# A change to a kernel

A Trainium2 kernel in Tile. Each change is traced through the code before it is run; then its result is given, and at the end why.

## The inputs

From the reference program:

~~~python
D_MODEL = 1024
BATCH = 1
SEQ = 256
DEPTH = 1
SSD_EXPAND = 2
SSD_D_INNER = SSD_EXPAND * D_MODEL
SSD_HEAD_DIM = 64
SSD_N_HEADS = SSD_D_INNER // SSD_HEAD_DIM
SSD_N_GROUPS = 4
SSD_HEADS_PER_GROUP = SSD_N_HEADS // SSD_N_GROUPS
SSD_D_STATE = 128
SSD_CONV_WIDTH = 4
SSD_CONV_DIM = SSD_D_INNER + 2 * SSD_N_GROUPS * SSD_D_STATE
DT_MIN = 0.001
DT_MAX = 0.1
A_MIN = 1.0
A_MAX = 16.0
RET_N_HEADS = 8
RET_QK_HEAD_DIM = D_MODEL // RET_N_HEADS
RET_V_HEAD_DIM = 2 * RET_QK_HEAD_DIM
RET_QK_DIM = RET_N_HEADS * RET_QK_HEAD_DIM
RET_V_DIM = RET_N_HEADS * RET_V_HEAD_DIM
ROPE_BASE = 10000.0
MAX_POS_OFFSET = 4096
CHUNK = 128
FFN_DIM = 2816
FFN_RESIDUAL_WEIGHT = 0.5
N_MOD = 9
EPS = 1e-6
MIX_IN_SIZES = (SSD_D_INNER, SSD_CONV_DIM, SSD_N_HEADS, RET_QK_DIM, RET_QK_DIM,
                RET_V_DIM, RET_V_DIM, D_MODEL, D_MODEL)
MIX_IN_DIM = sum(MIX_IN_SIZES)
kernel_name = "hybrid_ssd_retention_macaron_adaln"
~~~

The reference program's inputs, by name, type and shape:

~~~text
x: float32 [1, 256, 1024]
c: float32 [1, 1024]
positions: int32 [1, 256]
ada_w: float32 [1, 1024, 9216]
ada_b: float32 [1, 9216]
norm_ffn1_w: float32 [1, 1024]
ffn1_w_in: float32 [1, 1024, 5632]
ffn1_w_out: float32 [1, 2816, 1024]
norm_mix_w: float32 [1, 1024]
mix_w_in: float32 [1, 1024, 13344]
mix_gate_b: float32 [1, 2048]
ssd_conv_w: float32 [1, 4, 3072]
ssd_conv_b: float32 [1, 3072]
ssd_dt_bias: float32 [1, 32]
ssd_a_log: float32 [1, 32]
ssd_d: float32 [1, 32]
ssd_norm_w: float32 [1, 2048]
ret_norm_w: float32 [1, 2048]
w_br_ssd: float32 [1, 2048, 1024]
w_br_ret: float32 [1, 2048, 1024]
mix_w_out: float32 [1, 1024, 1024]
norm_ffn2_w: float32 [1, 1024]
ffn2_w_in: float32 [1, 1024, 5632]
ffn2_w_out: float32 [1, 2816, 1024]
norm_final_w: float32 [1024]
~~~

## The kernel

This version passes the check below. Parts that the changes do not touch are left out, as marked.

~~~python
import math
from contextlib import ExitStack
import contextlib
import numpy as np
import concourse.bacc as bacc
import concourse.bass as bass
import concourse.tile as tile
from concourse import mybir
from concourse._compat import with_exitstack
from concourse.bass_utils import run_bass_kernel_spmd
F32 = mybir.dt.float32
F32R = mybir.dt.float32r
I32 = mybir.dt.int32
AF = mybir.ActivationFunctionType
ALU = mybir.AluOpType
P = 128
T = 256
D = 1024
KD = D // P
FFN = 2816
NF = FFN // P
DI = 2048
NH = 32
EPS = 1e-6
N_MOD = 9
C_Z, C_XS, C_B, C_C, C_DT = 0, 2048, 4096, 4608, 5120
C_Q, C_K, C_V, C_G, C_GS, C_GR = 5152, 6176, 7200, 9248, 11296, 12320
MIX_IN = 13344
V_N1, V_N2, V_N3, V_AB = 0, 8, 16, 24
V_CW, V_CB = 96, 192
V_GB, V_SN, V_RN = 216, 232, 248
V_DS, V_DTB, V_AL = 264, 280, 312
N_VEC = 344
U_ROW = 320
HALVES_AT = {"still": (6, 1056), "alike": (48, 1072)}
K_TRI, K_M = 0, 128
K_INV, K_SGN = 256, 257
N_CONST = 258
H_ID, H_N1, H_AB = KD * T, KD * T + P, KD * T + P + KD
N_HEAD = H_AB + 2 * KD
STAGE_BUFS = 4
HALF_BUFS = 4
SLOTS = 17
WIDE_BUFS = 5
F1 = 8
ORDER = (
# ... lines 47 to 57 left out
def constants():
    c = np.zeros((P, N_CONST), np.float32)
    i = np.arange(P)
    c[:, K_TRI:K_TRI + P] = i[:, None] <= i[None, :]
    c[:, K_M:K_M + P] = 1.0 / D
    c[:, K_INV] = 10000.0 ** (-(i % 64) / 64.0)
    c[:, K_SGN] = np.where(i < 64, -1.0, 1.0)
    lg = np.log1p(-np.exp2(-5.0 - np.arange(8)))
    rel = np.arange(T)[None, :] - i[:, None]
    dm = np.where(rel >= 0, np.exp(lg[:, None, None] * np.maximum(rel, 0)), 0.0) * P ** -0.5
    dm = np.ascontiguousarray(dm.transpose(1, 0, 2).reshape(P, 8 * T)).astype(np.float32)
    return c, dm
@with_exitstack
def layer(ctx: ExitStack, tc: tile.TileContext, a, out, packing):
    nc = tc.nc
    pe, act, dve = nc.tensor, nc.scalar, nc.vector
    cst = ctx.enter_context(tc.tile_pool(name="cst", bufs=1))
    wp = ctx.enter_context(tc.tile_pool(name="wp", bufs=1))
    sp = ctx.enter_context(tc.tile_pool(name="sp", bufs=1))
    dp = ctx.enter_context(tc.tile_pool(name="dp", bufs=1, space=bass.MemoryType.DRAM))
    pp = ctx.enter_context(tc.tile_pool(name="pp", bufs=4, space=bass.MemoryType.PSUM))
    pm = ctx.enter_context(tc.tile_pool(name="pm", bufs=4, space=bass.MemoryType.PSUM))
    for tag, n, bufs in (("am", KD, 2), ("g", KD, 2), ("eb", 4, 1), ("gap", 8, 1)):
        sp.tile([P, n], F32, tag=tag, name=tag, bufs=bufs)
    uid = [0]
    def nm(s):
        uid[0] += 1
        return f"{s}_{uid[0]}"
    def proj_ps():
        return pp.tile([P, 2, T], F32, tag="proj", name=nm("proj"))
    def misc_ps():
        return pm.tile([P, 512], F32, tag="misc", name=nm("misc"))
    def stage():
        return wp.tile([P, 2048], F32, tag="wst", name=nm("wst"), bufs=STAGE_BUFS)
    used = {}
    def fetch(st, w, lay):
        n, at_ = st.shape[1], used.get(w, 0)
        used[w] = at_ + P * n
        packing.append((w, at_, n, lay))
        nc.sync.dma_start(st, a[w][at_:at_ + P * n].rearrange("(p n) -> p n", p=P))
    def load(w, r0, nk, c0, ncol):
        st = stage()[:, :nk * ncol]
        fetch(st, w, lambda m: m[r0:r0 + nk * P, c0:c0 + ncol].reshape(nk, P, ncol)
              .transpose(1, 0, 2))
        return st.rearrange("p (k n) -> p k n", k=nk)
    def weight_halves(kind="still"):
        t = wp.tile([P, 2048 + 64], F32R, tag="wh", name=nm("wh"), bufs=HALF_BUFS)
        return tuple(t[:, at_:at_ + 1024] for at_ in HALVES_AT[kind])
    def half(v, kind="still"):
        nk, n = v.shape[1], v.shape[2]
        hi, lo = weight_halves(kind)
        hi = hi[:, :nk * n].rearrange("p (k n) -> p k n", k=nk)
        lo = lo[:, :nk * n].rearrange("p (k n) -> p k n", k=nk)
        act.copy(hi, v)
        dve.tensor_tensor(lo, v, hi.bitcast(F32), ALU.subtract)
        return hi, lo
    def split_into(hi, lo, src):
        cast = act.copy(hi, src).ins
        return cast, dve.tensor_tensor(lo, src, hi.bitcast(F32), ALU.subtract).ins
    def mm3(o, l, r, first, last, skip=False, turned=False):
        if turned:
            pe.matmul(o, l[1], r[0], start=False, stop=False, skip_group_check=skip)
            pe.matmul(o, l[0], r[0], start=False, stop=False, skip_group_check=skip)
            pe.matmul(o, l[0], r[1], start=False, stop=False, skip_group_check=skip)
            return
        pe.matmul(o, l[0], r[0], start=first, stop=False, skip_group_check=skip)
        pe.matmul(o, l[0], r[1], start=False, stop=False, skip_group_check=skip)
        pe.matmul(o, l[1], r[0], start=False, stop=last, skip_group_check=skip)
    def at(pair, *idx):
        return pair[0][idx], pair[1][idx]
    def wide_at(u, kt):
        return u[2][:, kt, :], u[3][:, kt, :]
    al = slice(None)
    k = cst.tile([P, N_CONST], F32, name="k")
    head = cst.tile([P, N_HEAD], F32, name="head")
    h = head[:, :KD * T].rearrange("p (f t) -> p f t", f=KD)
    ident = head[:, H_ID:H_ID + P]
    triu = k[:, K_TRI:K_TRI + P]
    mean_m = k[:, K_M:K_M + P]
    dve.memset(head[:, :1], 0.0)
    ones = cst.tile([P, P], F32, name="ones")
    dve.memset(ones, 1.0)
    epsc = cst.tile([P, 1], F32, name="epsc")
    dve.memset(epsc, EPS)
    phase = {"load": None, "uses": []}
    def table(name):
        ins = act.preload_act_table_set(name).ins
        for u_ in phase["uses"]:
            tc.add_manual_dep(ins, u_.name, mybir.DependencyInfo(
                mybir.DependencyClass.NoSync, mybir.DependencyReason.DATA), reason="table order")
        phase.update(load=ins, uses=[])
    def lookup(*args, **kw):
        with tc.issue_after(phase["load"]):
            phase["uses"].append(act.activation(*args, **kw).ins)
    col = cst.tile([P, N_VEC], F32, name="col")
    cb = cst.tile([P, D], F32, name="cb")
    raw = cst.tile([P, N_MOD, KD], F32, name="raw")
    modc = cst.tile([P, N_MOD, KD], F32, name="modc")
    rope_c = cst.tile([P, T], F32, name="ropec")
    rope_s = cst.tile([P, T], F32, name="ropes")
    def ada_dots(st, j, f0):
        for i in range(st.shape[1]):
            dve.scalar_tensor_tensor(st[:, i, :], st[:, i, :], 1.0, cb, ALU.mult, ALU.mult,
                                     accum_out=raw[:, j, f0 + i:f0 + i + 1])
    def ada_rows(st, j, f0):
        n = st.shape[1] // D
        fetch(st, "ada_w", lambda m: m[:, j * D + f0 * P:j * D + (f0 + n) * P].T
              .reshape(n, P, D).transpose(1, 0, 2))
        return st.rearrange("p (f k) -> p f k", f=n)
    ada_room = [stage]
    def ada_piece(j, k2):
        ada_dots(ada_rows(ada_room[0](), j, 2 * k2), j, 2 * k2)
        if k2 == KD // 2 - 1:
            dve.tensor_tensor(modc[:, j, :], raw[:, j, :],
                              col[:, V_AB + j * KD:V_AB + (j + 1) * KD], ALU.add)
    ada_todo = [(j, k2) for j in (2, 4, 3, 5, 7, 6, 8) for k2 in range(KD // 2)]
    def ada_next(*which):
        if ada_todo and (not which or ada_todo[0][0] in which):
            ada_piece(*ada_todo.pop(0))
    def rstd(parts, mean):
        ps = misc_ps()
        for i, s in enumerate(parts):
            pe.matmul(ps[:, :T], mean, s, start=i == 0, stop=i == len(parts) - 1)
        rs = sp.tile([P, T], F32, tag="rs", name=nm("rs"), bufs=2)
        t = sp.tile([P, T], F32, tag="rt", name=nm("rt"), bufs=2)
# ... lines 183 to 189 left out
    def new_u():
        full = [sp.tile([P, KD, U_ROW], F32R, tag=n, name=nm(n), bufs=1) for n in ("uh", "ul")]
        return tuple(t[:, :, :T] for t in full) + tuple(t[:, :, :T + 2] for t in full)
    def u_tile(u, f, t, jsh):
        sh = modc[:, jsh, f:f + 1]
        act.activation(u[0][:, f, :], t, AF.Identity, bias=sh)
        dve.scalar_tensor_tensor(u[1][:, f, :], t, sh, u[0][:, f, :].bitcast(F32),
                                 ALU.add, ALU.subtract)
    sums = []
    def square_add(f):
        if f == 0:
            sums[:] = [sp.tile([P, T], F32, tag="ssum", name=nm("ssum"), bufs=1)]
            act.activation(sums[0], h[:, f, :], AF.Square)
            return
        sq = sp.tile([P, T], F32, tag="sq", name=nm("sq"), bufs=2)
        act.activation(sq, h[:, f, :], AF.Square)
        if f < KD - 1:
            dve.tensor_tensor(sums[0], sums[0], sq, ALU.add)
        else:
            sums.append(sq)
    def scale_col(vn, jsc):
        am = sp.tile([P, KD], F32, tag="am", name=nm("am"), bufs=2)
        dve.scalar_tensor_tensor(am, modc[:, jsc, :], 1.0, col[:, vn:vn + KD], ALU.add, ALU.mult)
        return am
    ready = []
    def modulated(ha, u, jsh, w, cols, at_kt=(1, 1), c_next=None):
        rs = []
        ps = early_project(w, cols, u, at_kt, lambda: rs.append(rstd(sums, mean_m)))
        rs = rs[0]
        if c_next is not None:
            st = load(w, 0, KD, c_next, 256)
            ready.append(half(st[:, :, :P]))
        for f in range(KD):
            t = ha(f)
            dve.tensor_tensor(t, t, rs, ALU.mult)
            u_tile(u, f, t, jsh)
        if c_next is not None:
            ready.append(half(st[:, :, P:]))
        b = sp.tile([P, 4], F32, tag="eb", name=nm("eb"), bufs=1)
# ... lines 229 to 232 left out
    def early_project(w, cols, u, at_kt, between):
        sts = [load(w, 0, KD, c0, 256) for c0 in cols]
        ps = [proj_ps().rearrange("p f t -> p (f t)") for _ in range(2)]
        ps += [misc_ps() for _ in range(2)]
        for kh in range(2):
            hv = [half(st[:, 4 * kh:4 * kh + 4, :]) for st in sts]
            for kk in range(4):
                kt = 4 * kh + kk
                for i in range(2):
                    if (kt, i) == at_kt:
                        between()
                    for f in range(2):
                        mm3(ps[2 * i + f][:, :T + 2], at(hv[i], al, kk, slice(f * P, (f + 1) * P)),
                            wide_at(u, kt), kt == 0, kt == KD - 1)
        return ps
    def pair_halves(w, c0):
        st = load(w, 0, KD, c0, 256)
        return [half(st[:, :, f * P:(f + 1) * P]) for f in range(2)]
    def pair_project(w, c0, u, ready=None):
        st = None if ready else load(w, 0, KD, c0, 256)
        ps = proj_ps()
        for f in range(2):
            hv = ready[f] if ready else half(st[:, :, f * P:(f + 1) * P])
            for kt in range(KD):
                mm3(ps[:, f, :], at(hv, al, kt), at(u, al, kt), kt == 0, kt == KD - 1,
                    turned=kt == 4)
        return ps
    def swiglu(fp, pg, pu, ah, alo, f0):
        n = pg.shape[1]
        s = fp.tile([P, 2, T], F32, tag="s", name=nm("s"), bufs=2)[:, :n, :]
        lookup(s, pg, AF.Silu)
        dve.tensor_tensor(s, s, pu, ALU.mult)
        return split_into(ah[:, f0:f0 + n, :], alo[:, f0:f0 + n, :], s)[1]
    def residual(jg, factor, am, ha, u, jsh):
        g = sp.tile([P, KD], F32, tag="g", name=nm("g"), bufs=2)
        dve.tensor_scalar(g, modc[:, jg, :], factor, None, ALU.mult)
        def shift():
            split_into(u[2][:, :, T:], u[3][:, :, T:],
                       modc[:, jsh, :].unsqueeze(2).broadcast_to([P, KD, 2]))
        def done(f, ps):
            if f == KD - 2:
                shift()
            dve.scalar_tensor_tensor(h[:, f, :], ps, g[:, f:f + 1], h[:, f, :], ALU.mult, ALU.add)
            square_add(f)
            act.activation(ha(f), h[:, f, :], AF.Copy, scale=am[:, f:f + 1])
            act.activation(u[0][:, f, :], h[:, f, :], AF.Copy, scale=am[:, f:f + 1])
            dve.tensor_tensor(u[1][:, f, :], ha(f), u[0][:, f, :].bitcast(F32), ALU.subtract)
        return done
    def contract(w, nk, acts, done, each=lambda: None):
        for f2 in range(KD // 2):
            ps = [proj_ps(), proj_ps()]
            for k0 in range(0, nk, 8):
                kn = min(8, nk - k0)
                st = load(w, k0 * P, kn, f2 * 256, 256)
                halved = {}
                last = kn if f2 or nk > 8 else 6
                todo = [(f, range(last)) for f in range(2)] + [(f, range(last, kn)) for f in range(2)]
                for f, kts in todo if last < kn else todo[:2]:
                    if f not in halved:
                        halved[f] = half(st[:, :, f * P:(f + 1) * P])
                    for kt in kts:
                        mm3(ps[f][:, 0, :], at(halved[f], al, kt), acts(k0 + kt),
                            k0 + kt == 0, k0 + kt == nk - 1, turned=kt == 4)
                    if k0 + kn == nk and kn - 1 in kts:
                        done(f2 * 2 + f, ps[f][:, 0, :])
                each()
    w1 = "ffn1_w_in"
    with (tc.tile_pool(name="ep", bufs=1) as ep,
          tc.manual_schedule(engines={e.engine for e in (pe, act, dve, nc.sync)})):
        table("silu_and_others")
        crow = ep.tile([1, D], F32, name="crow")
        nc.sync.dma_start(crow, a["c"])
        for queue, c0, c1 in ((act, 0, 4 * T), (nc.sync, 4 * T, N_HEAD)):
            queue.dma_start(head[:, c0:c1], a["head"][:, c0:c1])
        sts, wst = [], []
        def block(kt):
            ada, w = ep.tile([P, 2 * D], F32, tag="ada", name=nm("ada"), bufs=4), stage()
            def rows(i):
                return ada_rows(ada[:, i * D:(i + 1) * D], 1 - i, kt)
            def cols(*js):
                fetch(w[:, js[0] * F1 * P:(js[-1] + 1) * F1 * P], w1, lambda m: np.stack(
                    [m[kt * P:(kt + 1) * P, j * FFN:j * FFN + F1 * P] for j in js], axis=1))
            scale = rows(0)
            if kt == 1:
                cols(0)
            shift = rows(1)
            for js in ((0,), (1,)) if kt == 0 else ((1,),) if kt == 1 else ((0, 1),):
                cols(*js)
            sts.append((scale, shift))
            wst.append(w.rearrange("p (j n) -> p j n", j=2))
        def warm(n):
            ps = misc_ps()
            for i in range(n):
                pe.matmul(ps[:, :P], ones, ones, start=True, stop=True)
        for kt in range(3):
            block(kt)
        mean1 = ep.tile([P, P], F32, name="mean1")
        dve.memset(mean1, 1.0 / D)
        bn1 = ep.tile([P, KD], F32, name="bn1")
        cps, stat = [misc_ps() for _ in range(2)], misc_ps()
        for q in range(2):
            pe.matmul(cps[q], ones[0:1, :], crow[:, q * 512:(q + 1) * 512], start=True, stop=True)
        for i in range(2):
            f0 = 4 * i
            sq = ep.tile([P, 4, T], F32, tag="sq2", name=nm("sq2"), bufs=2)
# ... lines 338 to 346 left out
            for f in range(2 - i):
                for tt in range(2):
                    pe.matmul(stat[:, tt * P:(tt + 1) * P], sq[:, f, tt * P:(tt + 1) * P], mean1,
                              start=i == f == tt == 0, stop=i == tt == 1, skip_group_check=True)
        warm(1)
        u = new_u()
        am = sp.tile([P, KD], F32, tag="am", name=nm("am"), bufs=2)
        def halves(kt):
            return tuple(zip(*[weight_halves() for _ in range(2)]))
        def highs(kt, hw, j):
            act.copy(hw[0][j], wst[kt][:, j, :])
        def lows(kt, hw, j):
            dve.tensor_tensor(hw[1][j], wst[kt][:, j, :], hw[0][j].bitcast(F32), ALU.subtract)
        def scale_col1(kt):
            act.activation(am[:, kt:kt + 1], raw[:, 1, kt:kt + 1], AF.Identity,
                           bias=bn1[:, kt:kt + 1], scale=head[:, H_N1 + kt:H_N1 + kt + 1])
        def shift_col1(kt):
            act.activation(modc[:, 0, kt:kt + 1], raw[:, 0, kt:kt + 1], AF.Identity,
                           bias=head[:, H_AB + kt:H_AB + kt + 1])
        def normed(kt, rb):
            xn = ep.tile([P, T], F32, tag="xn", name=nm("xn"), bufs=2)
            dve.scalar_tensor_tensor(xn, h[:, kt, :], am[:, kt:kt + 1], rb, ALU.mult, ALU.mult)
            return xn
        def u_high(kt, xn):
            act.activation(u[0][:, kt, :], xn, AF.Identity, bias=modc[:, 0, kt:kt + 1])
        def u_low(kt, xn):
            if kt > 4:
                dve.tensor_tensor(u[1][:, kt, :], xn, u[0][:, kt, :].bitcast(F32), ALU.subtract)
                return
            dve.scalar_tensor_tensor(u[1][:, kt, :], xn, modc[:, 0, kt:kt + 1],
                                     u[0][:, kt, :].bitcast(F32), ALU.add, ALU.subtract)
        def first_mms(kt, hw):
            tiles = [(j, f) for j in range(2) for f in range(F1)]
            if kt == KD - 1:
                tiles.sort(key=lambda jf: jf[1] // 2)
            for w, x in ((0, 0), (0, 1), (1, 0)):
                for j, f in tiles:
                    pe.matmul(banks[f // 2][j][:, f % 2, :], hw[w][j][:, f * P:(f + 1) * P],
                              u[x][:, kt, :], start=kt == w == x == f % 2 == 0,
                              stop=kt == KD - 1 and w == f % 2 == 1, skip_group_check=True)
        ada_dots(sts[0][0], 1, 0)
        r = ep.tile([P, 2], F32, name="r2")
# ... lines 389 to 394 left out
        ps = misc_ps()
        for c in range(2):
            pe.matmul(ps[:, c * P:(c + 1) * P], r[:, c:c + 1].broadcast_to([P, P]), ident,
                      start=True, stop=True)
        warm(3)
# ... lines 400 to 404 left out
        rb = ep.tile([P, T], F32, name="rb")
        act.copy(rb, ps[:, :T])
        table("silu_and_others")
        lows(0, hw, 0)
# ... lines 409 to 412 left out
        for kt in range(KD):
            if kt + 3 < KD:
                block(kt + 3)
            if kt + 1 < KD:
                hw_next = halves(kt + 1)
                ada_dots(sts[kt + 1][0], 1, kt + 1)
                if kt > 3:
                    highs(kt + 1, hw_next, 0)
                    scale_col1(kt + 1)
                    highs(kt + 1, hw_next, 1)
                else:
                    scale_col1(kt + 1)
                    highs(kt + 1, hw_next, 0)
# ... lines 426 to 429 left out
                if kt > 3:
                    act.activation(xn, xn, AF.Identity, bias=modc[:, 0, kt + 1:kt + 2])
                else:
                    highs(kt + 1, hw_next, 1)
                lows(kt + 1, hw_next, 0)
# ... lines 435 to 438 left out
    with tc.tile_pool(name=nm("fp"), bufs=1, reuse_waits="tile") as fp:
        ah = fp.tile([P, NF, T], F32R, name=nm("ah"))
        alo = fp.tile([P, NF, T], F32R, name=nm("al"))
        nT = fp.tile([P, KD, T], F32, name="nT")
        ada_room[0] = lambda: fp.tile([P, 2 * D], F32, tag="ada", name=nm("ada"), bufs=3)
        with tc.manual_schedule(engines={act.engine, dve.engine}):
            ready[:] = pair_halves(w1, F1 * P)
            for p2 in range(3):
                swiglu(fp, banks[p2][0], banks[p2][1], ah, alo, 2 * p2)
        swiglu(fp, banks[3][0], banks[3][1], ah, alo, 6)
        nc.sync.dma_start(col, a["vecs"])
        nc.sync.dma_start(k, a["consts"])
        for p2 in range(4, NF // 2):
            f0 = 2 * p2
            pg = pair_project(w1, f0 * P, u, ready if p2 == 4 else None)
            pu = pair_project(w1, FFN + f0 * P, u)
            swiglu(fp, pg, pu, ah, alo, f0)
            ada_next(2, 4)
            if p2 == 8:
                posi = fp.tile([P, T], I32, name="posi")
                nc.sync.dma_start(posi, a["positions"].broadcast_to([P, T]))
                wk = fp.tile([P, 3, T], F32, name="wk")
                ang, rn, rr = wk[:, 0, :], wk[:, 1, :], wk[:, 2, :]
                dve.tensor_copy(ang, posi)
                dve.tensor_scalar(ang, ang, k[:, K_INV:K_INV + 1], None, ALU.mult)
                c1 = 6.28125
                c2 = float(np.float32(math.floor((2 * math.pi - c1) * 2 ** 20) / 2 ** 20))
                c3 = float(np.float32(2 * math.pi - c1 - c2))
                magic = 1.5 * 2 ** 23
                hpi = float(np.float32(math.pi / 2))
                pi_lo = 3.1415925
                for dst, quarter in ((rope_s, 0.0), (rope_c, 0.25)):
                    dve.tensor_scalar(rn, ang, 1 / (2 * math.pi), quarter, ALU.mult, ALU.add)
                    dve.tensor_scalar(rn, rn, magic, None, ALU.add)
                    dve.tensor_scalar(rn, rn, magic, None, ALU.subtract)
                    dve.scalar_tensor_tensor(rr, rn, -c1, ang, ALU.mult, ALU.add)
                    dve.scalar_tensor_tensor(rr, rn, -c2, rr, ALU.mult, ALU.add)
                    dve.scalar_tensor_tensor(rr, rn, -c3, rr, ALU.mult, ALU.add)
# ... lines 477 to 484 left out
        am = scale_col(V_N2, 4)
        contract("ffn1_w_out", NF, lambda kt: (ah[:, kt, :], alo[:, kt, :]),
                 residual(2, 0.5, am, lambda f: nT[:, f, :], u, 3), lambda: ada_next(3, 5))
        first = modulated(lambda f: nT[:, f, :], u, 3, "mix_w_in", (C_Z, C_Z + 256))
    ada_room[0] = stage
    with tc.tile_pool(name="mx", bufs=1, reuse_waits="tile") as mx:
        def slot(shape, dt=F32, name="s"):
            return mx.tile(shape, dt, tag="slot", name=nm(name), bufs=SLOTS)
        def slot2():
            return slot([P, 4, T], F32R), slot([P, 4, T], F32R)
        def small(shape, tag, bufs=1):
            return mx.tile(shape, F32, tag=tag, name=nm(tag), bufs=bufs)
        def wide(shape, dt=F32):
            return mx.tile(shape, dt, tag="m", name=nm("m"), bufs=WIDE_BUFS)
# ... lines 499 to 502 left out
        rows = dp.tile([2, NH, P], F32, name="rows")
        def conv_pair(f0, dst):
# ... lines 505 to 508 left out
            t = mx.tile([P, 2, T], F32, tag="cv", name=nm("cv"), bufs=2)
            for f in range(2):
                def wc(tap):
                    i = V_CW + tap * 24 + f0 + f
                    return col[:, i:i + 1]
# ... lines 514 to 522 left out
        def need(t):
            if now[0] != t:
                now[0] = t
                table(table_of[t])
# ... lines 527 to 529 left out
        def dt_tile():
            st = load(w_in, 0, KD, C_DT, NH)
            wd = weight_halves()[0][:, :KD * 2 * NH].rearrange("p (k n) -> p k n", k=KD)
            split_into(wd[:, :, :NH], wd[:, :, NH:], st)
            ps = proj_ps()
            for kt in range(KD):
                uh, ul = at(u, al, kt)
                if kt:
                    pe.matmul(ps[:NH, 0, :], wd[:, kt, :NH], ul, start=False, stop=False)
                pe.matmul(ps[:2 * NH, 0, :], wd[:, kt, :], uh, start=kt == 0, stop=kt == KD - 1)
                if not kt:
                    pe.matmul(ps[:NH, 0, :], wd[:, kt, :NH], ul, start=False, stop=False)
            work = wide([P, 12, NH])
            both, ahead = work[:2 * NH, 10], work[:, 11]
            dve.tensor_tensor(both, ident[:2 * NH, :NH], ident[:2 * NH, NH:2 * NH], ALU.add)
            dtr = wide([2 * NH, T])
            act.copy(dtr, ps[:2 * NH, 0, :])
            dt_parts.append((work, both, ahead, dtr))
        def dt_steps(work, both, ahead, dtr):
            need("e")
            ps = misc_ps()
            for c in range(2):
                pe.matmul(ps[:, c * NH:(c + 1) * NH], dtr[:, c * P:(c + 1) * P], both,
                          start=True, stop=True)
            v, e, s1, s2, pl = (work[:, 2 * i:2 * i + 2] for i in range(5))
# ... lines 555 to 572 left out
        def conv(p2):
            need("s")
            if p2 < 8:
                if p2 % 2 == 0:
                    xs[p2 // 2] = slot([P, 4, T])
                dst = xs[p2 // 2]
            else:
                dst = bT if p2 < 10 else cT
            conv_pair(2 * p2, dst[:, p2 % 2 * 2:p2 % 2 * 2 + 2, :])
        def silu_half(key, c0, p2):
            need("s")
            if p2 == 0:
                zs[key] = slot([P, 4, T])
            if key == ("z", 0):
                for f in range(4):
                    lookup(zs[key][:, f, :], first[f][0], AF.Silu, bias=first[f][1])
                return
            ps = pair_project(w_in, c0 + p2 * 256, u)
            lookup(zs[key][:, 2 * p2:2 * p2 + 2, :], ps, AF.Silu)
            if key == ("z", 2):
                zs_last[0] = phase["uses"][-1]
# ... lines 594 to 596 left out
        def bc_products():
            cbm = slot([P, 4, 2, P])
            for g2 in range(2):
                ps = misc_ps()
                for gg in range(2):
                    g = g2 * 2 + gg
                    pe.matmul(ps[:, gg * T:(gg + 1) * T], bT[:, g, :P], cT[:, g, :],
                              start=True, stop=True)
                ps = ps.rearrange("p (g c l) -> p g c l", g=2, c=2)
                dve.tensor_tensor(cbm[:, g2 * 2:g2 * 2 + 2, 0, :], ps[:, :, 0, :],
                                  triu.unsqueeze(1).broadcast_to([P, 2, P]), ALU.mult)
                act.copy(ahead[:, g2 * 2:g2 * 2 + 2, :], ps[:, :, 1, :])
            ps = misc_ps()
            for g in range(4):
                pe.matmul(ps[:, g * P:(g + 1) * P], bT[:, g, P:], cT[:, g, P:],
                          start=True, stop=True)
            dve.tensor_tensor(cbm[:, :, 1, :], ps.rearrange("p (g l) -> p g l", g=4),
                              triu.unsqueeze(1).broadcast_to([P, 4, P]), ALU.mult)
            cbs.append(cbm)
        ones_r = mx.tile([P, P], F32R, tag="onesr", name="onesr", bufs=1)
        def decays():
            act.copy(ones_r, ones)
            ps = misc_ps()
            for c in range(2):
                pe.matmul(ps[:, c * NH:(c + 1) * NH], triu, av[:, c, :], start=True, stop=True)
            dve.tensor_copy(cs, ps[:, :64].rearrange("p (c h) -> p c h", c=2))
            ps = misc_ps()
            pe.matmul(ps[:, :NH], ones, av[:, 0, :], start=True, stop=True)
            dve.tensor_tensor(dend, ps[:, :NH], cs[:, 0, :], ALU.subtract)
            ps = misc_ps()
            for c in range(2):
                pe.matmul(ps[:NH, c * P:(c + 1) * P], av[:, c, :], triu, start=True, stop=True)
            rw = wide([NH, T])
            dve.tensor_copy(rw, ps[:NH, :T])
            nc.gpsimd.dma_start(rows.rearrange("c h l -> h c l"),
                                rw.rearrange("h (c l) -> h c l", c=2))
        turned, merged, zs_last, summed, squared = {}, [None], [None], {}, {}
        def behind(ins):
            return tc.issue_after(ins) if ins else contextlib.nullcontext()
        def ssd_turn(g):
            xd = slot([P, 2, 512])
            blocks = xd.rearrange("p c (b n) -> p (c b) n", b=4)
            with behind(merged[0] if g == 2 else None):
                dve.transpose(blocks.rearrange("p b (f q) -> p b f q", f=4),
                              xs[g].rearrange("p f (b t) -> p b f t", b=8))
            xD = dp.tile([8, 32, 512], F32, name=nm("xD"))
            for i in range(4):
                nc.gpsimd.dma_start(xD[:, :, i * P:(i + 1) * P].rearrange("b t n -> t b n"),
                                    blocks[32 * i:32 * i + 32])
            nc.gpsimd.dma_start(xd, xD.rearrange("(c b) t n -> (b t) c n", c=2))
            turned[g] = xd
        def ssd_states(g):
            st, xd = turned.pop(g), slot([P, 2, 512])
            for c in range(2):
                to = xd[:, c, :].rearrange("p (f h i q) -> p h i f q", h=2, i=2, f=4)
# ... lines 652 to 661 left out
        def mask_rows(g):
            ec = small([P, 512], "ec", 2)
            m = [wide([P, 8, P]) for _ in range(2)]
            masks[g] = ec, m
            for c in range(2):
                nc.gpsimd.dma_start(m[c], rows[c:c + 1, 8 * g:8 * g + 8, :].broadcast_to([P, 8, P]))
            for hh in range(2):
                src = rows[1:2, 8 * g:8 * g + 8, :].rearrange("o (i two) l -> two o i l", two=2)[hh]
                nc.gpsimd.dma_start(ec[hh * 64:hh * 64 + 64, :].rearrange("p (i l) -> p i l", i=4),
                                    src.broadcast_to([64, 4, P]))
        def ssd_masks(g, c):
# ... lines 673 to 676 left out
            for hl in range(8):
                hd = 8 * g + hl
                with behind((squared[2] if c else zs_last[0]) if g == 3 else None):
                    act.activation(m[c][:, hl, :], m[c][:, hl, :], AF.Relu,
                                   bias=cs[:, c, hd:hd + 1], scale=-1.0)
# ... lines 682 to 684 left out
        def mask_scores(g):
            for c in range(2):
                with behind(summed.get(g - 1) if g < 3 else None):
                    dve.tensor_tensor(masks[g][1][c], masks[g][1][c],
                                      cbs[0][:, g, c, :].unsqueeze(1).broadcast_to([P, 8, P]),
                                      ALU.mult)
        def ssd_back(g):
            (xd, xe), (ec, m) = states.pop(g), masks.pop(g)
            for f2 in range(2):
                py = misc_ps()
                for f in range(2):
                    for hh in range(2):
                        hl = (f2 * 2 + f) * 2 + hh
                        for c in range(2):
                            pe.matmul(py[hh * 64:hh * 64 + 64, f * T + c * P:f * T + (c + 1) * P],
                                      xd[:, c, hl * 64:hl * 64 + 64], m[c][:, hl, :],
                                      start=True, stop=True)
# ... lines 702 to 707 left out
            for f in range(4):
                pe.matmul(po[:, f * P:(f + 1) * P], xe[:, f * P:(f + 1) * P], ahead[:, g, :],
                          start=True, stop=True)
            dve.tensor_tensor(ec, ec, po, ALU.mult)
# ... lines 712 to 714 left out
        def mean_halves(n, s):
            hi, lo = (mx.tile([P, T], F32R, tag=t, name=nm(t), bufs=1) for t in ("sqh", "sql"))
            cast = act.activation(hi, s, AF.Copy, scale=1.0 / n).ins
            low = dve.scalar_tensor_tensor(lo, s, 1.0 / n, hi.bitcast(F32), ALU.mult, ALU.subtract)
            return (hi, lo), cast, low.ins
        def norm_a(g):
            y, sz = xs[g], zs["z", g]
            dve.tensor_tensor(y, y, sz, ALU.mult)
            squared[g] = act.activation(sz, y, AF.Square).ins
            dve.tensor_tensor(sz[:, 0:2, :], sz[:, 0:2, :], sz[:, 2:4, :], ALU.add)
            dve.tensor_tensor(sz[:, 0, :], sz[:, 0, :], sz[:, 1, :], ALU.add)
            halves["s", g], _, summed[g] = mean_halves(512, sz[:, 0, :])
        def norm_b(g):
            need("e")
            y = xs.pop(g)
            zs.pop(("z", g))
            rs = rstd(halves.pop(("s", g)), ones_r)
            for f in range(4):
                i = V_SN + 4 * g + f
                dve.scalar_tensor_tensor(y[:, f, :], y[:, f, :], col[:, i:i + 1], rs,
                                         ALU.mult, ALU.mult)
            hl = slot2()
            split_into(hl[0], hl[1], y)
            hls["s", g] = hl
        totals, gates = {}, {}
        def branch(n, w, g, q):
            if g == 0 and q == 0:
                totals[n] = [slot([P, 4, T]) for _ in range(2)]
            hl, dst = hls[n, g], totals[n][q]
# ... lines 744 to 746 left out
            for f2 in range(2):
                hv = half(st[:, :, f2 * 256:(f2 + 1) * 256])
                ps = proj_ps()
                for f in range(2):
                    for kt in range(4):
                        mm3(ps[:, f, :], at(hv, al, kt, slice(f * P, (f + 1) * P)),
                            at(hl, al, kt), kt == 0, kt == 3)
                r = dst[:, f2 * 2:f2 * 2 + 2, :]
                if g == 0:
                    act.copy(r, ps)
                else:
                    dve.tensor_tensor(r, r, ps, ALU.add)
        def gate_tile(n, c0, vb, p2, func):
            if p2 == 0:
                gates[n] = [slot([P, 4, T]) for _ in range(2)]
            ps = pair_project(w_in, c0 + p2 * 256, u)
            if func == AF.Sigmoid:
                need("g")
            for f in range(2):
                i = p2 * 2 + f
                (lookup if func == AF.Sigmoid else act.activation)(
                    gates[n][i // 4][:, i % 4, :], ps[:, f, :], func,
                    bias=col[:, vb + i:vb + i + 1])
        def gate_ssd():
            need("g")
            for q in range(2):
                lookup(gates["s"][q], gates["s"][q], AF.Sigmoid)
                dve.tensor_tensor(totals["s"][q], totals["s"][q], gates["s"][q], ALU.mult)
        vn, v_ps = [], []
        def v_tile(p2):
# ... lines 777 to 781 left out
            for c in range(2):
                ps = v_ps[c].rearrange("p d t -> p (d t)")
                for kt in range(k0, k0 + 4):
                    mm3(ps, at(u, al, kt, slice(c * P, (c + 1) * P)),
                        at(hv[kt % 4 // 2], al, kt % 2), kt == 0, kt == KD - 1)
            if k0:
                vn.append(slot([P, 2, 2, T]))
                for c in range(2):
                    act.copy(vn[-1][:, :, c, :], v_ps[c])
        def rotary(c0, dst):
            ps = pair_project(w_in, c0, u)
            t = mx.tile([P, 2, T], F32, tag="cv", name=nm("rt"), bufs=2)
            for lo_, hi_ in ((0, 64), (64, 0)):
                act.copy(t[lo_:lo_ + 64], ps[hi_:hi_ + 64])
            dve.tensor_tensor(t, t, rope_s.unsqueeze(1).broadcast_to([P, 2, T]), ALU.mult)
            dve.tensor_tensor(dst, ps, rope_c.unsqueeze(1).broadcast_to([P, 2, T]), ALU.mult)
            dve.tensor_tensor(dst, dst, t, ALU.add)
        qk = {}
        def rope_pair(n, c0, g):
            if g % 2 == 0:
                qk[n, g // 2] = slot([P, 4, T])
            rotary(c0 + g * 256, qk[n, g // 2][:, (g % 2) * 2:(g % 2) * 2 + 2, :])
        dms, scs, pys = {}, {}, {}
        def ret_scores(hd):
            if hd % 2 == 0:
                dm = small([P, 512], ("xe", "st", "bn", "ec")[hd // 2], 2 if hd == 6 else 1)
                nc.sync.dma_start(dm, a["dmask"][:, hd * T:(hd + 2) * T])
                dms[hd // 2] = dm.rearrange("p (h t) -> p h t", h=2)
            dmask = dms[hd // 2]
            q, kk = qk["q", hd // 4][:, hd % 4, :], qk["k", hd // 4][:, hd % 4, :]
            ps = misc_ps()
            pe.matmul(ps[:, :T], kk[:, :P], q, start=True, stop=True)
            pe.matmul(ps[:, T:T + P], kk[:, P:], q[:, P:], start=True, stop=True)
            sc = wide([P, T + P])
            dve.tensor_tensor(sc[:, :T], ps[:, :T], dmask[:, hd % 2, :], ALU.mult)
            dve.tensor_tensor(sc[:, T:], ps[:, T:T + P], dmask[:, hd % 2, :P], ALU.mult)
            scs[hd] = sc
        def ret_values(hd):
            sc, v = scs.pop(hd), vn[hd // 2][:, hd % 2]
            py = misc_ps().rearrange("p (e t) -> p e t", e=2)
            for eh in range(2):
                es = slice(eh * P, (eh + 1) * P)
                pe.matmul(py[:, eh, :], v[:, 0, es], sc[:, :T], start=True, stop=False)
                pe.matmul(py[:, eh, P:], v[:, 1, es], sc[:, T:], start=False, stop=True)
            sq = mx.tile([P, 2, T], F32, tag="cv", name=nm("rsq"), bufs=2)
            act.activation(sq, py, AF.Square)
# ... lines 828 to 832 left out
        def ret_norm(hd):
# ... lines 834 to 845 left out
            hl = hls["r", hp]
            split_into(hl[0][:, r, :], hl[1][:, r, :], y)
        steps = {
            "dt": dt_tile, "conv": conv, "decays": decays, "bc": bc_products,
# ... lines 850 to 860 left out
        }
        for step in ORDER.split():
            name, *args = step.split(".")
            steps[name](*map(int, args))
        tot_s, tot_r, gate_r = totals["s"], totals["r"], gates["r"]
        mh = [slot2() for _ in range(2)]
        for q in range(2):
            for p2 in range(2):
# ... lines 869 to 871 left out
                dve.tensor_tensor(t, t, tot_s[q][:, r, :], ALU.add)
                cast, _ = split_into(mh[q][0][:, r, :], mh[q][1][:, r, :], t)
        phase["uses"].append(cast)
        while ada_todo[0][0] == 7:
            ada_next()
        table("natural_log_exp_and_others")
        am = scale_col(V_N3, 7)
        hA = [slot([P, 4, T]) for _ in range(2)]
        def ha(f):
            return hA[f // 4][:, f % 4, :]
        contract("mix_w_out", 8, lambda kt: at(mh[kt // 4], al, kt % 4),
                 residual(5, 1.0, am, ha, u, 6), lambda: ada_next(6))
        ready.clear()
        first = modulated(ha, u, 6, "ffn2_w_in", (0, FFN), (2, 0), 256)
    table("silu_and_others")
    with tc.tile_pool(name=nm("fp"), bufs=1, reuse_waits="tile") as fp:
        ah, alo = (fp.tile([P, NF, T], F32R, name=nm(name)) for name in ("ah", "al"))
        w1 = "ffn2_w_in"
        hN = fp.tile([P, 2, D], F32, name="hN")
        gb = fp.tile([P, D], F32, name="gb")
        wf = fp.tile([P, D], F32, name="wf")
        for p2 in range(NF // 2):
            if p2 == 0:
                s = fp.tile([P, 2, T], F32, tag="s", name=nm("s"), bufs=2)
                for f in range(2):
                    lookup(s[:, f, :], first[f][0], AF.Silu, bias=first[f][1])
                    dve.scalar_tensor_tensor(s[:, f, :], first[2 + f][0], first[2 + f][1],
                                             s[:, f, :], ALU.add, ALU.mult)
                split_into(ah[:, 0:2, :], alo[:, 0:2, :], s)
            else:
                pg = pair_project(w1, p2 * 256, u, ready if p2 == 1 else None)
                pu = pair_project(w1, FFN + p2 * 256, u)
                low = swiglu(fp, pg, pu, ah, alo, 2 * p2)
            if p2 > 1:
                ada_next()
            if p2 == 6:
                hT = fp.tile([P, 8, 2 * P], F32, name="hT")
                hD = dp.tile([8, 32, D], F32, name="hD")
                with tc.issue_after(low):
                    for tt in range(2):
                        dve.transpose(
                            hT[:, 4 * tt:4 * tt + 4].rearrange("p j (f t) -> p j f t", f=KD),
                            h[:, :, tt * P:(tt + 1) * P].rearrange("p f (j t) -> p j f t", j=4))
                for i in range(4):
                    nc.gpsimd.dma_start(hD[:, :, i * 256:(i + 1) * 256].rearrange("b t n -> t b n"),
                                        hT[32 * i:32 * i + 32])
                nc.gpsimd.dma_start(hN, hD.rearrange("(c j) t n -> (j t) c n", c=2))
            if p2 == 1:
                nc.sync.dma_start(wf, a["norm_final_w"].broadcast_to([P, D]))
            if p2 == 6:
                g = sp.tile([P, KD], F32, tag="g", name=nm("g"), bufs=2)
                dve.tensor_scalar(g, modc[:, 8, :], 0.5, None, ALU.mult)
                grow = dp.tile([4, KD, 32], F32, name="grow")
                for i in range(4):
                    nc.gpsimd.dma_start(grow[i].rearrange("f p -> p f"), g[32 * i:32 * i + 32, :])
                nc.gpsimd.dma_start(gb, grow.rearrange("i f p -> (i f p)").unsqueeze(0)
                                    .broadcast_to([P, D]))
        table("sqrt_and_others")
        ss = fp.tile([P, 2, 4], F32, name="ss6")
        def gated(tt, ps, c0, n, i):
            cs_ = slice(c0, c0 + n)
            t = fp.tile([P, 512], F32, tag="t", name=nm("t"), bufs=2)[:, :n]
            o = hN[:, tt, cs_]
            if i == 0:
                dve.tensor_tensor(t, ps, gb[:, cs_], ALU.mult)
                ps = t
            dve.tensor_tensor(t, o, ps, ALU.add)
            q = fp.tile([P, 512], F32, tag="q", name=nm("q"), bufs=1)[:, :n]
            act.activation(q, t, AF.Square, accum_out=ss[:, tt, i:i + 1])
            dve.tensor_tensor(o, t, wf[:, cs_], ALU.mult)
        for bi in range(2):
            c0, per, split = bi * 512, 4, NF - 6 if bi else NF
            ps = [proj_ps().rearrange("p f t -> p (f t)") for _ in range(2)]
            hvs = []
            def product(o, tt, kt, part, first, last):
                mm3(o, at((ah, alo), al, kt, slice(tt * P, (tt + 1) * P)),
                    at(hvs[kt // 2], al, kt % 2, part), first, last)
            for k0 in range(0, NF, per):
                kn = min(per, NF - k0)
                st = load("ffn2_w_out", k0 * P, kn, c0, 512)
                if bi:
                    dve.tensor_tensor(st, st, gb[:, 512:].unsqueeze(1).broadcast_to([P, kn, 512]),
                                      ALU.mult)
                hvs += [half(st[:, k2:k2 + 2, :], "alike") for k2 in range(0, kn, 2)]
                for kt in range(k0, min(k0 + kn, split)):
                    for tt in range(2):
                        product(ps[tt], tt, kt, al, kt == 0, kt == (split if tt else NF) - 1)
            if not bi:
                for tt in range(2):
                    gated(tt, ps[tt], 0, 512, 0)
        dve.tensor_tensor(hN[:, 1, 512:], hN[:, 1, 512:], ps[1], ALU.add)
        for tt, q in ((0, None), (1, 0), (1, 1)):
            part = al if q is None else slice(q * T, (q + 1) * T)
            o = ps[0] if q is None else proj_ps()[:, 0, :]
            for kt in range(split, NF):
                product(o, tt, kt, part, q is not None and kt == split, kt == NF - 1)
            gated(tt, o, 512 + (q or 0) * T, 512 if q is None else T, 1 + (q or 0))
            if q == 0:
                s3 = ss[:, tt, 3:4]
                dve.tensor_tensor(s3, ss[:, tt, 0:1], ss[:, tt, 1:2], ALU.add)
                dve.tensor_scalar(s3, s3, 1.0 / D, EPS, ALU.mult, ALU.add)
                continue
            if q is None:
                dve.tensor_scalar(ss[:, 0, 3:4], ss[:, 0, 0:1], 1.0 / D, EPS, ALU.mult, ALU.add)
            r = ss[:, tt, 1 + (q or 0):2 + (q or 0)]
            lookup(r, r, AF.Sqrt, bias=ss[:, tt, 3:4], scale=1.0 / D)
            dve.reciprocal(r, r)
            rows = slice(tt * P, (tt + 1) * P)
            lo_, up = hN[:, tt, :384], hN[:, tt, 384:]
            if tt == 0:
                act.activation(hN[:, 0, :], hN[:, 0, :], AF.Copy, scale=r)
                nc.sync.dma_start(out[rows, :], hN[:, 0, :])
            else:
                dve.tensor_scalar(up, up, r, None, ALU.mult)
                nc.sync.dma_start(out[rows, 384:], up)
                act.activation(lo_, lo_, AF.Copy, scale=r)
                act.dma_start(out[rows, :384], lo_)
_SHAPES = {
    "positions": (1, T), "ada_w": (D, N_MOD * D), "ffn1_w_in": (D, 2 * FFN),
    "ffn1_w_out": (FFN, D), "mix_w_in": (D, MIX_IN), "w_br_ssd": (DI, D), "w_br_ret": (DI, D),
    "mix_w_out": (D, D), "ffn2_w_in": (D, 2 * FFN), "ffn2_w_out": (FFN, D),
    "norm_final_w": (1, D), "c": (1, D),
}
_BLOCKED = ("ada_w", "ffn1_w_in", "ffn1_w_out", "mix_w_in", "w_br_ssd", "w_br_ret", "mix_w_out",
            "ffn2_w_in", "ffn2_w_out")
_VECS = ("norm_ffn1_w", "norm_mix_w", "norm_ffn2_w", "ada_b", "ssd_conv_w", "ssd_conv_b",
         "mix_gate_b", "ssd_norm_w", "ret_norm_w")
def kernel(**inputs):
    nc = bacc.Bacc("TRN2", target_bir_lowering=False, num_devices=1,
                   dynamic_dma_scratch_size=8192)
    arrays, aps = {}, {}
    consts, dmask = constants()
    given = {n: np.ascontiguousarray(np.asarray(inputs[n]).reshape(s)) for n, s in _SHAPES.items()}
    block, lane = np.arange(D) // P, np.arange(D) % P
    order = lane // 32 * 256 + block * 32 + lane % 32
    for n in ("ffn1_w_in", "mix_w_in", "ffn2_w_in"):
        given[n] = given[n][order]
    for n in ("ffn1_w_out", "mix_w_out"):
        given[n] = given[n][:, order]
    given["ada_w"] = given["ada_w"].reshape(D, N_MOD, D)[:, :, order].reshape(D, N_MOD * D)
    flat = {n: np.asarray(inputs[n]) for n in _VECS}
    for n in ("norm_ffn1_w", "norm_mix_w", "norm_ffn2_w", "ada_b"):
        flat[n] = flat[n].reshape(-1, D)[:, order]
    vecs = [flat[n].reshape(-1, P) for n in _VECS]
    d = np.repeat(np.asarray(inputs["ssd_d"]).reshape(NH // 2, 2).T, 64, axis=0)
    rows = [np.broadcast_to(np.asarray(inputs[n]).reshape(1, NH), (P, NH))
            for n in ("ssd_dt_bias", "ssd_a_log")]
    given["vecs"] = np.ascontiguousarray(np.concatenate([np.concatenate(vecs).T, d, *rows], axis=1))
    given["consts"], given["dmask"] = consts, dmask
    x = np.asarray(inputs["x"]).reshape(T, D)[:, order].reshape(T, KD, P).transpose(2, 1, 0).reshape(P, KD * T)
    given["head"] = np.ascontiguousarray(np.concatenate(
        [x, np.eye(P, dtype=np.float32), given["vecs"][:, V_N1:V_N1 + KD],
         given["vecs"][:, V_AB:V_AB + 2 * KD]], axis=1))
    for name, v in given.items():
        arrays[f"in_{name}_dram"] = v
        shape = (v.size,) if name in _BLOCKED else v.shape
        aps[name] = nc.dram_tensor(f"in_{name}_dram", shape, mybir.dt.from_np(v.dtype),
                                   kind="ExternalInput").ap()
    out = nc.dram_tensor("out_0_dram", (T, D), F32, kind="ExternalOutput").ap()
    with tile.TileContext(nc) as tc:
        packing = []
        layer(tc, aps, out, packing)
    for name in _BLOCKED:
        arrays[f"in_{name}_dram"] = np.concatenate(
            [np.ascontiguousarray(lay(given[name])).reshape(P * n)
             for w, at_, n, lay in packing if w == name])
        assert arrays[f"in_{name}_dram"].size == given[name].size
    r = run_bass_kernel_spmd(nc, [arrays], core_ids=[0])
    return r.results[0]["out_0_dram"].reshape(1, T, D)
~~~

## The check

Each version is built for the chip and then run in the instruction-level simulator with its race detector on. The run must end, and the outputs must be finite and agree with the reference within bounds. A version can fail by a data race, a semaphore race, a deadlock, NaN or inf, wrong values, a read of memory that it has not written, or a refusal by the build. The simulator fills memory that was never written with NaN and refuses most reads of bytes that still belong to an earlier tile. Tile gives a tile its slot at its first write; tiles of one tag take their slots in the order in which the code first writes them, while other ready work may be reordered; a deadlock over slots is found when the kernel is built. The race detector takes semaphore waits and drains, with what follows from them, as order. Queue order serves between TensorE's matmuls and transposes, except in the row-tile case below; on another engine it does not order a compute instruction's write after an earlier compute instruction's read, whatever the distance. It also counts as data races, when nothing orders them, two engines on one PSUM bank and 32-partition quadrant, reads included; two matmuls from different row tiles of one tiling mode into one bank and quadrant; and two Pool instructions in which different Q7 cores both read or both write the same 16 partitions, the cores being counted from each operand's start partition. A wait on an engine's compute instruction covers its earlier compute instructions. Most reads of SBUF or PSUM bytes last written under another tensor's name are refused, padding included.

## Change 1, to the kernel above

~~~diff
--- before.py
+++ after.py
@@ -928,6 +928,9 @@
                                     .broadcast_to([P, D]))
         table("sqrt_and_others")
         ss = fp.tile([P, 2, 4], F32, name="ss6")
+        ident_r = fp.tile([P, P], F32R, name="identr")
+        act.copy(ident_r, ident)
+        rest = [fp.tile([P, T], F32R, name="rest") for _ in range(2)]
         def gated(tt, ps, c0, n, i):
             cs_ = slice(c0, c0 + n)
             t = fp.tile([P, 512], F32, tag="t", name=nm("t"), bufs=2)[:, :n]
@@ -935,7 +938,10 @@
             if i == 0:
                 dve.tensor_tensor(t, ps, gb[:, cs_], ALU.mult)
                 ps = t
-            dve.tensor_tensor(t, o, ps, ALU.add)
+            if i == 2:
+                t = ps
+            else:
+                dve.tensor_tensor(t, o, ps, ALU.add)
             q = fp.tile([P, 512], F32, tag="q", name=nm("q"), bufs=1)[:, :n]
             act.activation(q, t, AF.Square, accum_out=ss[:, tt, i:i + 1])
             dve.tensor_tensor(o, t, wf[:, cs_], ALU.mult)
@@ -943,9 +949,9 @@
             c0, per, split = bi * 512, 4, NF - 6 if bi else NF
             ps = [proj_ps().rearrange("p f t -> p (f t)") for _ in range(2)]
             hvs = []
-            def product(o, tt, kt, part, first, last):
+            def product(o, tt, kt, part, first, last, turned=False):
                 mm3(o, at((ah, alo), al, kt, slice(tt * P, (tt + 1) * P)),
-                    at(hvs[kt // 2], al, kt % 2, part), first, last)
+                    at(hvs[kt // 2], al, kt % 2, part), first, last, turned=turned)
             for k0 in range(0, NF, per):
                 kn = min(per, NF - k0)
                 st = load("ffn2_w_out", k0 * P, kn, c0, 512)
@@ -960,11 +966,16 @@
                 for tt in range(2):
                     gated(tt, ps[tt], 0, 512, 0)
         dve.tensor_tensor(hN[:, 1, 512:], hN[:, 1, 512:], ps[1], ALU.add)
+        split_into(*rest, hN[:, 1, 512 + T:])
         for tt, q in ((0, None), (1, 0), (1, 1)):
             part = al if q is None else slice(q * T, (q + 1) * T)
             o = ps[0] if q is None else proj_ps()[:, 0, :]
+            if q == 1:
+                for i, r in enumerate(rest):
+                    pe.matmul(o, ident_r, r, start=i == 0, stop=False)
             for kt in range(split, NF):
-                product(o, tt, kt, part, q is not None and kt == split, kt == NF - 1)
+                product(o, tt, kt, part, q == 0 and kt == split, kt == NF - 1,
+                        turned=q is not None and kt == split + 1)
             gated(tt, o, 512 + (q or 0) * T, 512 if q is None else T, 1 + (q or 0))
             if q == 0:
                 s3 = ss[:, tt, 3:4]
@@ -977,13 +988,14 @@
             lookup(r, r, AF.Sqrt, bias=ss[:, tt, 3:4], scale=1.0 / D)
             dve.reciprocal(r, r)
             rows = slice(tt * P, (tt + 1) * P)
-            lo_, up = hN[:, tt, :384], hN[:, tt, 384:]
+            lo_, mid, up = hN[:, tt, :384], hN[:, tt, 384:704], hN[:, tt, 704:]
             if tt == 0:
                 act.activation(hN[:, 0, :], hN[:, 0, :], AF.Copy, scale=r)
                 nc.sync.dma_start(out[rows, :], hN[:, 0, :])
             else:
-                dve.tensor_scalar(up, up, r, None, ALU.mult)
-                nc.sync.dma_start(out[rows, 384:], up)
+                for piece, c0, c1 in ((mid, 384, 704), (up, 704, D)):
+                    dve.tensor_scalar(piece, piece, r, None, ALU.mult)
+                    nc.sync.dma_start(out[rows, c0:c1], piece)
                 act.activation(lo_, lo_, AF.Copy, scale=r)
                 act.dma_start(out[rows, :384], lo_)
 _SHAPES = {
~~~

### Trace

1. The hunks in order.
 - Hunk 1: three new allocations in the last `fp` pool (`bufs=1`). They are `ident_r` [128,128] F32R named "identr", filled by `act.copy(ident_r, ident)`, and `rest`, a list of two [128,256] F32R tiles, both with `name="rest"` and no tag.
 - Hunk 2: `gated` with `i == 2` takes `t = ps` in place of the add of `o`.
 - Hunk 3: `product` gains `turned`.
 - Hunk 4: `split_into(*rest, hN[:, 1, 512 + T:])`. For q == 1, two identity matmuls seed `o`. `first` becomes `q == 0 and kt == split`, and `turned` is set at `kt == split + 1`.
 - Hunk 5: the store of the second row block is cut at column 704.

2. `ident_r`. The source `ident = head[:, H_ID:H_ID + P]` is columns 2048..2175 of `head`, loaded by the head DMAs. Updates to `h` cover only columns 0..2047, so the identity is intact. ScalarE writes SBUF as F32R and reads F32, as `act.copy(hi, v)` does in `half`. Copy needs no special table set, because cheap functions are in every set. The only reader of `ident_r` is PE for q == 1, after the copy. This place holds.

3. The two `rest` tiles. Which slots do they get? The call passes `name="rest"` with no `tag=` and no `bufs=`, in a pool opened with `bufs=1`. A tile without a tag takes its default tag from its name, and tiles of one tag share the pool's slots. Whether that default comes from the assigned variable or from the `name` argument, the word is `rest` both times. Elsewhere two live tiles made by one expression are kept apart: `name=nm(name)` for "ah" and "alo" gives different numbered names, and `tag=t` in `mean_halves` gives "sqh" and "sql". Here neither is done. So tag "rest" has one slot of 1024 bytes per partition for two tiles.

4. Run by hand against that one slot. `split_into(hi, lo, src)` has `hi = rest[0]`, `lo = rest[1]`.
 - `act.copy(hi, src)` is the first write of rest[0], which takes the only slot.
 - `dve.tensor_tensor(lo, src, hi.bitcast(F32), ALU.subtract)` is the first write of rest[1] and also a read of rest[0].
 - The slot comes free when every accessor of rest[0] is done. Those are the copy, this very subtract, and the later `pe.matmul(o, ident_r, r, start=i == 0, stop=False)` with i = 0.
 - The subtract therefore waits for a release that depends on the subtract itself. Apart from that self-dependence, the release also waits for a matmul that comes later in code order.
 No reordering helps: reading rest[0] while writing rest[1] is one instruction. With one slot, the allocation can never be satisfied.

5. Could the pair legitimately have two slots? The pool line is `tc.tile_pool(name=nm("fp"), bufs=1, reuse_waits="tile")`, and no `bufs=2` appears on the `rest` call, unlike `tag="s"` or `tag="t"`, which carry it. `reuse_waits="tile"` concerns how reuse waits, and its full effect is not printed. Nothing in its name gives a second slot. Only a default tag that is unique per call would open this, and that contradicts tags defaulting to the variable's name so that loop tiles share.

6. Does an equal name get refused earlier as a duplicate? No printed line shows a check on names. Names repeated over calls are otherwise run through `nm`, which leaves that question undecided. A cycle over slots is what the lines themselves show.

7. Hunk 2, `gated(1, o, 768, 256, 2)`. `t` is a PSUM view of 256 columns. `act.activation(q, t, AF.Square, ...)` reads PSUM on ScalarE. `dve.tensor_tensor(o, t, wf[:, cs_], ALU.mult)` has one PSUM input and one SBUF input, so the one-PSUM-input limit is kept. Both engines read one bank. Tile serializes two engines on one bank within a tensor. The write of `hN[:, 1, 768:1024]` comes after the split read it, a dependency Tile tracks on hN.

8. Values for q == 1. Seeds: `ident_r` transposed is itself, so the two matmuls put hi + lo of hN columns 768..1023 into `o`, the first with start=True. NF = 22 and split = 16, so kt runs 16..21. `first` is False for all, so the products accumulate on the seed. kt = 17 is turned, with all three products start=False, and kt = 21 stops the group. The sum equals the old add to about fp32r pair precision. For q == 0, kt = 16 starts and kt = 17 is turned after it, which is sound. For q None, `ps[0]` already holds kt 0..15, `first` is `q == 0`, hence False, and `turned` is False. This matches the old arithmetic.

9. Names: `for i, r in enumerate(rest)` binds `r`, later rebound by `r = ss[:, tt, ...]` before `lookup(r, r, ...)`. Harmless.

10. Stores: `mid` is 384..703 and `up` is 704..1023, written to `out[rows, 384:704]` and `out[rows, 704:1024]`. With `lo_` 0..383 the row is covered once. The pieces are disjoint, and each DMA follows its own scaling by tracked dependency.

11. Space: growth is 512 bytes plus at most 2048 per partition. Some tiles sit in left-out lines, so the exact total cannot be formed, but the growth is small.

12. Weighing. Arithmetic, PSUM use and stores hold. The fault in steps 3 and 4 is certain on any schedule if the two `rest` tiles share one slot, as their equal name and `bufs=1` say. It would be met when the kernel is built, before any value exists. The forecast is a deadlock over the slot of tag "rest". The residual doubt is how the builder treats two equal names.

Verdict before the run: it deadlocks (chance of passing: 7 in 100).

### Result

The version deadlocked.

~~~text
DeadlockException: Deadlock detected!
Tile rest_8927 (needed by I-9270, InstTensorTensor from kernel.py::116) is waiting for a slot of tag 'rest' (without tag= or offset=, a tile's tag is its name) of pool 'fp_784' (bufs=1); all of that tag's slots are held by rest_8926.
If the tiles on a line above must be live at the same time, raise bufs= for their tag or give some of them another tag.
  line 1043, in kernel: with tile.TileContext(nc) as tc:
~~~

## Trying a fix

Steps 3 and 4 of the trace found this fault: tile rest_8927, needed by the InstTensorTensor I-9270, is the low half that the subtract in `split_into` writes, and rest_8926, the high half it reads, holds the only slot of tag 'rest' in pool 'fp_784' (bufs=1). The pair needs two slots.

~~~diff
--- before.py
+++ after.py
@@ -931,5 +931,5 @@
         ident_r = fp.tile([P, P], F32R, name="identr")
         act.copy(ident_r, ident)
-        rest = [fp.tile([P, T], F32R, name="rest") for _ in range(2)]
+        rest = [fp.tile([P, T], F32R, name=name) for name in ("resth", "restl")]
         def gated(tt, ps, c0, n, i):
             cs_ = slice(c0, c0 + n)
~~~

Two names give two tags with one slot each, so the subtract can write the low half while it reads the high half, and both live on to the identity matmuls. `rest` remains a list of two. The pool grows by 1024 bytes per partition over the failing version. Steps 7, 8 and 10 hold, so space and an untested seeding of `o` are the remaining risks. Chance of passing: 87 in 100.

The patched version passed the check.

The run confirms that two names give the pair the two slots it needs and that the pool still has room; the patched version was not run on a chip. The patch cures the fault for the check, adds no order and keeps every part of the change. It costs 1024 bytes per partition over the failing version. No other printed place shows the same slip. The seeding of `o` and the split store passed together with it, and neither was run alone.

## Why change 1 failed

The deciding rule stands in the message: a tile made with neither `tag=` nor `offset=` has its name as its tag. Before the change no pair was needed here, since `gated` added `hN` directly. The one comprehension that makes `ah` and `alo` in this pool passes its names through `nm`, which numbers each of them, so those two tiles never share a tag.

On a chip. The build stops while the instructions are being ordered, so no program exists and nothing reaches a chip.

The trace in hindsight. Steps 3 and 4 decided it, and they hold. Step 5's doubt about a default tag unique per call is settled by the message, which says that the tag is the name. Step 6's doubt is settled too, since the build took both equal names and went on to the slots.

Step 11 could form no exact total because of left-out lines; the patched version, with both tiles in slots of their own, was built and passed, so they fit.

To carry over. When a change makes several tiles in one SBUF or PSUM pool with neither `tag=` nor `offset=`, check whether their names are equal: tiles of equal names share one tag, and no more of them can be live at the same time than that tag has slots, which with `bufs=1` is one.
